# A change to a kernel

A Trainium2 kernel in raw Bass. Each change is traced through the code before it is run; then its result is given, and at the end why.

## The inputs

From the reference program:

~~~python
D_MODEL = 1024
BATCH = 1
SEQ = 512
DEPTH = 1
DEC_BATCH = 8
DEC_SEQ = 1
PAST_LEN = 2048
PAGE_SIZE = 128
MLA_HEADS = 8
MLA_NOPE = 64
MLA_ROPE = 32
MLA_V = 64
MLA_Q_RANK = 384
MLA_KV_RANK = 256
MLA_ROW = MLA_KV_RANK + MLA_ROPE
DSA_HEADS = 8
DSA_KV_HEADS = 2
DSA_HEAD_DIM = 64
DSA_GROUP = DSA_HEADS // DSA_KV_HEADS
IDX_HEADS = 8
IDX_DIM = 64
TOPK_MAX = 256
D_MIX = MLA_HEADS * MLA_V + DSA_HEADS * DSA_HEAD_DIM
N_BUCKETS = 32
MAX_DISTANCE = 128
ROPE_THETA = 10000.0
D_FF = ((8 * D_MODEL + 3 * 256 - 1) // (3 * 256)) * 256
Q_BLOCK = 128
EPS = 1e-6
IN_SPLITS = (MLA_Q_RANK, MLA_KV_RANK, MLA_ROPE,
             DSA_HEADS * DSA_HEAD_DIM, DSA_KV_HEADS * DSA_HEAD_DIM, DSA_KV_HEADS * DSA_HEAD_DIM,
             IDX_HEADS * IDX_DIM, IDX_DIM, IDX_HEADS)
D_IN = sum(IN_SPLITS)
MLA_SCALE = (MLA_NOPE + MLA_ROPE) ** -0.5
DSA_SCALE = DSA_HEAD_DIM ** -0.5
IDX_SCALE = (IDX_DIM * IDX_HEADS) ** -0.5
kernel_name = 'hymba_mla_dsa_adaln_decode_step'
~~~

The reference program's inputs, by name, type and shape:

~~~text
x_prompt: float32 [1, 512, 1024]
x_sample: float32 [8, 1, 1024]
c_prompt: float32 [1, 1024]
c_sample: float32 [8, 1024]
cache_mla: float32 [1, 160, 128, 288]
cache_kv: float32 [1, 160, 128, 2, 2, 64]
cache_idx: float32 [1, 160, 128, 64]
page_table: int32 [8, 16]
rel_bias: float32 [32, 8]
w_ada: float32 [1, 1024, 6144]
b_ada: float32 [1, 6144]
g_norm_mix: float32 [1, 1024]
g_norm_ffn: float32 [1, 1024]
w_in: float32 [1, 1024, 2024]
g_q_lat: float32 [1, 384]
w_uq: float32 [1, 384, 8, 96]
g_kv_lat: float32 [1, 256]
w_ukv: float32 [1, 256, 8, 128]
g_mla_q_nope: float32 [1, 64]
g_mla_q_rope: float32 [1, 32]
g_mla_k_nope: float32 [1, 64]
g_mla_k_rope: float32 [1, 32]
g_dsa_q: float32 [1, 64]
g_dsa_k: float32 [1, 64]
g_out: float32 [1, 1024]
w_out: float32 [1, 1024, 1024]
w_ffn_in: float32 [1, 1024, 5632]
w_ffn_out: float32 [1, 2816, 1024]
~~~

## The kernel

This version passes the check below. Parts that the changes do not touch are left out, as marked.

~~~python
from contextlib import ExitStack
import numpy as np
import concourse.bass as bass
from concourse import mybir
F32 = mybir.dt.float32
F32R = mybir.dt.float32r
I32 = mybir.dt.int32
ALU = mybir.AluOpType
ACT = mybir.ActivationFunctionType
AXX = mybir.AxisListType.X
RMAX = bass.bass_isa.ReduceOp.max
RADD = bass.bass_isa.ReduceOp.add
D, SEQ, NB, PAST, PAGE = 1024, 512, 8, 2048, 128
NPG = PAST // PAGE
H, NOPE, ROPE, VD = 8, 64, 32, 64
QK = NOPE + ROPE
QR, KVR = 384, 256
ROW = KVR + ROPE
HD, IDX = 64, 64
TOPK_P, TOPK_S = min(256, SEQ // 4), min(256, (PAST + 1) // 4)
NBUCK, MAXD = 32, 128
DFF = 2816
EPS = 1e-6
T = SEQ + NB
HT = T // 2
KD = D // 128
KF = DFF // 128
MLA_SCALE = float(QK) ** -0.5
DSA_SCALE = float(HD) ** -0.5
IDX_SCALE = float(IDX * 8) ** -0.5
NEG = -1e30
TAKEN = -3e38
C_KV, C_KR, C_Q, C_K, C_V, C_QI, C_KI, C_WI = 384, 640, 672, 1184, 1312, 1440, 1952, 2016
G_MIX, G_FFN, G_OUT, G_QL, G_KVL, G_Q, G_KN, G_KR, G_DQ, G_DK, N_GAIN = 0, 8, 16, 24, 27, 29, 30, 30, 31, 32, 33
# ... lines 35 to 54 left out
    def bucket(d):
        d = np.maximum(d, 0)
        lr = np.log((np.maximum(d, 16).astype(f) / f(16)).astype(f)) / f(np.log(MAXD / 16))
        large = np.minimum(16 + (lr * f(16)).astype(np.int32), NBUCK - 1)
        return np.where(d < 16, d, large)
# ... lines 60 to 64 left out
    only = np.where(np.arange(128)[:, None] == np.arange(NB)[None, :], 0.0, NEG).astype(f)
    rows = np.arange(128)
    sel = np.zeros((128, 192), f)
# ... lines 68 to 71 left out
    sel[rows, 80] = rows % 8
# ... lines 73 to 76 left out
def units():
    u = [("qlat", 3, 128), ("v", 1, 128), ("kvlat", 2, 128), ("kidx", 1, 128), ("krope", 1, 96)]
    u += [(f"q{t}", 1, 128) for t in range(4)] + [("k", 1, 128)]
    u += [(f"qi{t}", 1, 128) for t in range(4)] + [("widx", 1, 8)]
    u += [(f"qc{h}", 1, QK) for h in range(H)] + [(f"kn{h}", 1, NOPE) for h in range(H)]
    return u
def kind(name):
    return name.rstrip("0123456789")
NORMED = {"qlat", "kvlat", "krope", "q", "k", "qc", "kn"}
ROPED = {"krope", "qc"}
def build(nc, a, o):
    U = units()
    stack = ExitStack()
    with stack as ctx:
        place = {}
        def sb(name, shape, dt=F32):
            place[name] = (nc.sbuf_base + 31) // 32 * 32
            return ctx.enter_context(nc.sbuf_tensor(name, shape, dt))
        def rounded(name, shape):
            return nc.alloc_sbuf_tensor_at(name + "_r", shape, F32R, offset=place[name])
        sems = {}
        def sem(name):
            if name not in sems:
                sems[name] = ctx.enter_context(nc.semaphore(name))
            return sems[name]
# ... lines 102 to 104 left out
        r1 = sb("r1", [128, 8320])
        qiz = sb("qiz", [128, 8, T])
        wring = sb("wring", [128, 5632])
# ... lines 108 to 112 left out
        tok = sb("tok", [128, 5, 608])
# ... lines 114 to 123 left out
        psA = ctx.enter_context(nc.psum_tensor("psA", [128, 2, 2, 512], F32))
        psV = ctx.enter_context(nc.psum_tensor("psV", [128, 2, 2, 512], F32))
        ident, flip, ones = mats[:, 0, :], mats[:, 1, :], mats[:, 2, :]
        block64, block96, rot96 = mats[:, 3, :], mats[0:QK, 4, 0:QK], mats[0:QK, 5, 0:QK]
        qcat, kcat, qz = wide[:, 0:8, :], wide[:, 8:16, :], wide[:, 16:24, :]
        wflat = wide[:].rearrange("p a t -> p (a t)")
# ... lines 130 to 145 left out
        A_XT = [nA + i for i in range(7)]; nA += 7
        A_SS = nA; nA += 1
# ... lines 148 to 157 left out
        A_TOK = nA; nA += 5
        A_WT = nA; nA += 1
        IQ = [(qt, h) for qt in range(1, 4) for h in range(H)]
        A_IQ = nA; nA += len(IQ)
        V_BIAS = nV; nV += 3
        A_VM = nA; nA += 4
        A_QS = nA; nA += 1
        A_UT = nA; nA += 2
        A_AQ = nA; nA += 1
        V_KN = nV; nV += 1
        V_WC = nV; nV += 2
        A_IP = nA; nA += 16
        V_IS = nV; nV += 1
        V_ISW = nV; nV += 1
        AT = [(g, qt, h) for g in range(2) for qt in range(4) for h in range(H)]
        A_PT, V_S = nA, nV
        nA += len(AT); nV += len(AT)
        A_OL = nA; nA += 1
        V_OV = nV; nV += 1
        V_BF = nV; nV += 3
        A_KD, V_SD = nA, nV
        nA += 4 * NB; nV += 2
        V_SN = nV; nV += 1
        A_PD = nA; nA += 3
        A_OD = nA; nA += 1
        A_MIX = nA; nA += 2
        V_OUT = nV; nV += 8
        A_SS2 = nA; nA += 1
        PADA, PADV = nA % 2, nV % 2
        nA += PADA; nV += PADV
        A_G, V_U = nA, nV
        nA += KF; nV += KF
        V_DN = nV; nV += 8
        A_Y = nA; nA += 5
# ... lines 192 to 200 left out
        top8 = sb("top8", [128, 8])
        trev, toep = wring[:, 0:2048], wring[:, 2050:4098]
        by_sample = lambda x: wring[:, x * 136:(x + 1) * 136].rearrange("p (b s) -> p b s", b=NB)
        sct, key_i, key_hi, key_lo, above, equal, before = (by_sample(x) for x in range(7))
        as_int = lambda w: w.bitcast(I32)
        thr, cand, step_up, counts, room = (wring[:, 952 + 8 * x:960 + 8 * x] for x in range(5))
        ends = wring[:, 992:1008]
        earlier = wring[:, 1008:1136]
        totals = psA[:, 0, 1, :]
        ip = r1[:, 3848:5896].rearrange("p (s n) -> p s n", s=2)
        kiT = r1[:, 0:1024].rearrange("p (s n) -> p s n", s=2)
        irel = r1[:, 6144:7168]
        w1 = r1[:, 7168:8320]
        sel = sb("sel", [128, 192])
        selb = sb("selb", [NB, 128])
        ptab = sb("ptab", [128, NB], I32)
# ... lines 217 to 229 left out
        ssnew = sb("ssnew", [NB, 8])
        qflat = qiz[:].rearrange("p a t -> p (a t)")
        bm64, s64, ohf = r1[0:64, 0:2049], r1[0:64, 2049:4098], r1[0:32, 2049:4098]
        qs8 = r1[0:NB, 3072:3840]
        pgs = wflat[:, 0:9216].rearrange("p (s j n) -> p s j n", s=2, j=NPG)
        kx = [psV[:, x, :, 0:260] for x in range(2)]
        lps = [psA[:, x, 0, :] for x in range(2)]
        krps, ropeps, latp = psA[:, 0, 1, :], psA[:, 1, 1, 0:128], psA[:, 1, 1, 0:256]
        sq2 = [wring[:, 3072 + x * 512:3584 + x * 512] for x in range(2)]
        krow, krT, ropeS = wflat[:, 11264:11776], wring[:, 4096:4608], wring[:, 4608:4736]
        heads = lambda w: w.rearrange("p (h d) -> p h d", h=H)
        m8 = lambda x: msk[:, x * 136:(x + 1) * 136].rearrange("p (j h) -> p j h", h=8)
        dots, sums, sfull = [m8(0), m8(1)], [m8(2), m8(3)], [m8(4), m8(5)]
        pm32 = [r1[:, 6208 + x * 544:6752 + x * 544].rearrange("p (j h) -> p j h", h=32) for x in range(2)]
        pm = [w[:, :, 0:8] for w in pm32]
        newp = heads(krF[0:NB, 0:512])
        snew, rnew = small[0:NB, 48:56], small[0:NB, 56:64]
        onlyc = sb("onlyc", [128, NB])
        hstat = sb("hstat", [128, 4, 8])
        kdT = wring[:, 3072:4096].rearrange("p (s n) -> p s n", s=2)
        ptd = wring[:, 4096:5184].rearrange("p (j r) -> p j r", j=17)
        ptb = wring[:, 5184:5456].rearrange("p (s j h) -> p s j h", s=2, j=17)
        olb = r1[:, 4160:6208].rearrange("p (b r) -> p b r", b=NB)
        olT = wflat[:, 11776:11904].rearrange("p (k r) -> p k r", k=2)
        kvp = [w.rearrange("p (j n) -> p j n", j=NPG) for w in (qflat[:, 0:4096], wflat[:, 0:4096], wflat[:, 4608:8704])]
        V_ORDER = (6, 7, 5, 0, 1, 2, 3, 4)
        V_LOADS = [16 * n for n in (3, 3, 2, 4, 4, 3, 5, 5)]
        od = wflat[0:8, 9728:10752].rearrange("p (b n) -> p b n", b=NB)
        odT = wflat[:, 10752:10816].rearrange("p (b h) -> p b h", b=NB)
        mask_rows = nc.dram_tensor("mask_rows", [NB, PAST + 1], F32, kind="Internal").ap()
        toepv = toep.rearrange("p (h n) -> p h n", h=H)
        mixT = hT
        bias_rows = nc.dram_tensor("bias_rows", [8, 384], F32, kind="Internal").ap()
        MQ = {1: (0, 256), 2: (256, 640), 3: (640, 1152)}
        actT = wide[:, 0:KF, :]
        yt = hT[:].rearrange("p a t -> p (a t)")[:, 0:2048].rearrange("p (s n) -> p s n", s=2)
        SPLIT, NT = 4, 8 + 2 * KF
        r1_r, wring_r = rounded("r1", [128, 8320]), rounded("wring", [128, 5632])
        hT_r, qiz_r, wide_r = rounded("hT", [128, KD, T]), rounded("qiz", [128, 8, T]), rounded("wide", [128, 24, T])
        wide_flat_r = wide_r[:].rearrange("p a t -> p (a t)")
        tok_r, wukv_r = rounded("tok", [128, 5 * 608]), rounded("wukv", [128, 2 * H * 128])
        latT_r, kT_r, vT_r = rounded("latT", [128, 2, T]), rounded("kT", [128, T]), rounded("vT", [128, T])
        wtab = r1_r[:, 0:4160].rearrange("p (x l g n) -> p x l g n", x=2, l=2, g=4)
        lhi = [wide_flat_r[:, 9216 + x * 512:9728 + x * 512] for x in range(2)]
        llo = [wide_flat_r[:, 10240 + x * 512:10752 + x * 512] for x in range(2)]
        wraw = [wring[:, s * 1024:(s + 1) * 1024] for s in range(SPLIT)]
        wlow = [wring_r[:, s * 1024:(s + 1) * 1024] for s in range(SPLIT)]
        whigh = [r1_r[:, 5200 + s * 1024:6224 + s * 1024] for s in range(3)] + [wring_r[:, 4096:5120]]
        WD = KF // 2 * 128
        draw = [wring[:, s * WD:(s + 1) * WD] for s in range(SPLIT)]
        dlow = [wring_r[:, s * WD:(s + 1) * WD] for s in range(SPLIT)]
        qizflat_r = qiz_r[:].rearrange("p a t -> p (a t)")
# ... lines 282 to 288 left out
        sa = lambda n: psA[:, n % 2]
        sv = lambda n: psV[:, n % 2]
        a_full, a_free, v_full, v_free = sem("a_full"), sem("a_free"), sem("v_full"), sem("v_free")
        in_loaded, const_loaded, wres_loaded = sem("in_loaded"), sem("const_loaded"), sem("wres_loaded")
        ada_full, ada_part, ada_sum, ada_done, c_zeroed, ada_first = (sem(x) for x in ("ada_full", "ada_part", "ada_sum", "ada_done", "c_zeroed", "ada_first"))
        ada_w = [sem(f"ada_w{s}") for s in range(4)]
        aslot = lambda s: (wflat[:, 0:2048], wflat[:, 2048:4096], wflat[:, 5720:7768],
                           tok[:].rearrange("p a n -> p (a n)")[:, 0:2048])[s].rearrange("p (k n) -> p k n", k=KD)
        win_w = [sem(f"win_w{s}") for s in range(4)]
        c_silu, eps_set, amod_done, hT_scaled, hT_done = sem("c_silu"), sem("eps_set"), sem("amod_done"), sem("hT_scaled"), sem("hT_done")
# ... lines 299 to 317 left out
        smax, gmax, shifted, p_exp, psum_ready, gsum, pm_ready = (sem(x) for x in ("smax", "gmax", "shifted", "p_exp", "psum_ready", "gsum", "pm_ready"))
        lat_pv, lat_out, s64_ready, p64_exp, p64_ready, ptb_ready, d_pv, d_out = (sem(x) for x in (
            "lat_pv", "lat_out", "s64_ready", "p64_exp", "p64_ready", "ptb_ready", "d_pv", "d_out"))
        rows_ready = sem("rows_ready")
        new_score, new_in, cnt_ready, cnt_total = (sem(x) for x in ("new_score", "new_in", "cnt_ready", "cnt_total"))
        totals_read = sem("totals_read")
        STEPS = 32
# ... lines 325 to 327 left out
        down_used, w_high, w_split, x_high, x_split, a_high, a_split = (sem(x) for x in ("down_used", "w_high", "w_split", "x_high", "x_split", "a_high", "a_split"))
        normed = [i for i in range(len(U)) if kind(U[i][0]) in NORMED]
        roped = [i for i in range(len(U)) if kind(U[i][0]) in ROPED]
        UI = {U[i][0]: i for i in range(len(U))}
        def gain_col(name, t):
            k = kind(name)
            c = {"qlat": G_QL + t, "kvlat": G_KVL + t, "krope": G_KR, "q": G_DQ, "k": G_DK, "qc": G_Q, "kn": G_KN}[k]
            return c
        def sp_program(sp):
# ... lines 337 to 354 left out
            def ada_load(c):
                if c >= 4:
                    sp.wait_ge(ada_full, c - 3)
                sp.dma_start(aslot(c % 4), wada[:, :, c * 256:(c + 1) * 256]).then_inc(ada_w[c % 4], 16)
            for c in range(4):
                ada_load(c)
            sp.dma_start(sel[:], a["k_sel"]).then_inc(const_loaded, 16)
            for c in range(4, 8):
                ada_load(c)
# ... lines 364 to 407 left out
            def __init__(self, v):
                self.v, self.n = v, 0
            def __call__(self, ins):
                self.n += 1
                ins.then_inc(dve_chain, 1)
                self.v.wait_ge(dve_chain, self.n)
        def sp_decode(sp):
            sp.wait_ge(new_score, 1)
            sp.dma_start(sct[127:128, :, NPG:NPG + 1], small[0:NB, 32:33], allow_slow_non_contiguous=True).then_inc(new_in, 16)
            sp.wait_ge(top_done, 1)
            sp.dma_start(mask_rows[:, 0:PAST].rearrange("b (p s) -> p b s", s=NPG), sct[:, :, 0:NPG]).then_inc(mask_out, 16)
            sp.dma_start(mask_rows[:, PAST:PAST + 1].rearrange("b (p s) -> p b s", s=1), sct[127:128, :, NPG:NPG + 1],
                         allow_slow_non_contiguous=True).then_inc(mask_out, 16)
            sp.wait_ge(mask_out, 32)
            sp.wait_ge(lat_pv, NB)
            sp.dma_start(ohf, a["k_onehot"][:, 384:384 + PAST + 1]).then_inc(far_loaded, 16)
            sp.wait_ge(v_free, V_BF + 3)
            sp.dma_start(s64, bass.AP(mask_rows.tensor, 0, [[PAST + 1, NB], [0, 8], [1, PAST + 1]])).then_inc(mask_back, 16)
# ... lines 426 to 429 left out
            def load(s, src, col):
                sp.dma_start(pieces(wraw[s]), src[:, :, bass.ds(col, 128)]).then_inc(tail_w[s], 16)
# ... lines 432 to 449 left out
            def load_down(s, m, half):
                sp.dma_start(pieces(draw[s]), wd[:, half * (KF // 2):(half + 1) * (KF // 2), bass.ds(m, 128)]).then_inc(down_w[s], 16)
# ... lines 452 to 468 left out
        def win_count(n):
            c = 0
            for m in range(n % 4, n + 1, 4):
                k = kind(U[win_tiles[m][0]][0])
                c += 4 if k in ("q", "kidx") else 2
            return 16 * c
        def pe_program(pe):
            def sumsq(job, src, need, count):
                if job >= 2:
                    pe.wait_ge(a_free, job - 1)
                pe.wait_ge(need, count)
                for hf in range(2):
                    for k in range(KD):
                        mm = pe.matmul(sa(job)[:, hf, 0:HT], ones, src[:, k, hf * HT:(hf + 1) * HT],
                                       start=(k == 0), stop=(k == KD - 1))
                mm.then_inc(a_full, 1)
# ... lines 485 to 503 left out
            def ada_chunk(c):
                pe.wait_ge(ada_w[c % 4], 16 * (c // 4 + 1))
                if c >= 2:
                    pe.wait_ge(ada_done, c - 1)
                w, out = aslot(c % 4), psV[:, 1, c % 2, 0:256]
                for k in range(KD):
                    q = 32 * (k % 4)
                    mm = pe.matmul(out[q:q + 32], cT[:, k, :], w[:, k, :], start=(k < 4), stop=(k >= 4), skip_group_check=True)
                mm.then_inc(ada_full, 1)
            def ada_turn(c):
                if c == 0:
                    pe.wait_ge(const_loaded, 16)
                pe.wait_ge(ada_part, c + 1)
                for x in range(2):
                    mm = pe.matmul(psV[:, 1, c % 2, 256 + x * 9:265 + x * 9], apart[c % 2][:, x * 128:(x + 1) * 128], strip_sum(),
                                   start=True, stop=True, skip_group_check=True)
                mm.then_inc(ada_sum, 1)
# ... lines 521 to 666 left out
            def idx_product(n):
                b, g = divmod(n, 2)
                pe.wait_ge(a_free, A_IP + n + 1)
                return pe.matmul(sv(V_IS)[:, g, :], w1[:, b * 128:(b + 1) * 128], kiT[:, n % 2, :], start=(b == 0), stop=(b == 7),
                                 skip_group_check=True)
# ... lines 672 to 692 left out
            NA = len(AT)
            for u in range(-1, NA + 2):
# ... lines 695 to 700 left out
                if u % 2 == 1 and 0 < u < NA:
                    pe.wait_ge(cnt_ready, u // 2 + 1)
                    pe.matmul(totals[:, 0:8], ones, counts, start=True, stop=True, skip_group_check=True).then_inc(cnt_total, 1)
                if 1 <= u <= NA:
                    g, qt, h = AT[u - 1]
# ... lines 706 to 723 left out
            pe.matmul(totals[:, 8:16], ones, ends[:, 0:8], start=True, stop=True, skip_group_check=True)
            pe.matmul(totals[:, 16:24], earlier, ends[:, 8:16], start=True, stop=True, skip_group_check=True).then_inc(cnt_total, 1)
            pe_decode(pe)
            pe_tail(pe)
        def pe_decode(pe):
            G = NB * NPG
            def turn(p):
                b, j = divmod(2 * p, NPG)
                if j == 0:
                    pe.wait_ge(mla_pages[b % 2], 16 * (b // 2 + 1))
                if p >= 2:
                    pe.wait_ge(lat_split, p - 1)
                for x in range(2):
                    for k in range(2):
                        c = x * 256 + k * 128
                        mm = pe.transpose(lps[p % 2][:, c:c + 128], pgs[:, b % 2, j + x, k * 128:(k + 1) * 128], ident)
                mm.then_inc(lat_turned, 1)
# ... lines 741 to 756 left out
            def rope_turn(b):
                pe.wait_ge(kr_packed, b + 1)
                if b >= 1:
                    pe.wait_ge(kr_taken, b)
                for c in range(4):
                    mm = pe.transpose(krps[:, c * 128:(c + 1) * 128], krow[:, c * 128:(c + 1) * 128], ident)
                mm.then_inc(kr_turned, 1)
            def rope_product(b):
                pe.wait_ge(kr_taken, b + 1)
                if b >= 2:
                    pe.wait_ge(lat_out, b - 1)
                for c in range(4):
                    mm = pe.matmul(ropeps[:, c * 32:(c + 1) * 32], krT[:, c * 128:(c + 1) * 128], qrope[:, b, :], start=True, stop=True,
                                   skip_group_check=True)
                mm.then_inc(rope_full, 1)
            def weigh(b):
                pe.wait_ge(pm_ready, b + 1)
                pe.wait_ge(rope_taken, min(b + 2, NB))
                for j in range(NPG + 1):
                    rows = pgs[:, b % 2, j, 0:KVR] if j < NPG else tok[:, 4, 0:KVR]
                    q = 32 * (j % 4)
                    mm = pe.matmul(latp[q:q + 32], pm32[b % 2][:, j, :], rows, start=(j < 4), stop=(j > NPG - 4), skip_group_check=True)
                mm.then_inc(lat_pv, 1)
            pe.wait_ge(totals_read, 1)
# ... lines 781 to 800 left out
            for k in range(2):
                for b in range(NB):
                    c = k * 64 + b * 8
                    mm = pe.matmul(sa(n)[:, 0, c:c + 8], olb[:, b, k * 128:(k + 1) * 128], sel[:, 64:72], start=True, stop=True,
                                   skip_group_check=True)
            mm.then_inc(a_full, 1)
            pe.wait_ge(a_free, n + 1)
            pe.wait_ge(v_free, V_OV - 1)
            for h in range(H):
                for k in range(2):
                    mm = pe.matmul(sv(V_OV)[(h % 2) * 64:(h % 2) * 64 + 64, 0, (h // 2) * 8:(h // 2) * 8 + 8],
                                   wukv[:, k, h * 128 + 64:(h + 1) * 128], olT[:, k, :].rearrange("p (b h) -> p h b", b=NB)[:, h, :],
                                   start=(k == 0), stop=(k == 1), skip_group_check=True)
            mm.then_inc(v_full, 1)
            pe.wait_ge(far_loaded, 16)
# ... lines 816 to 826 left out
            def k_turn(b, c4):
                n = A_KD + b * 4 + c4
                pe.wait_ge(kv_rows[b % 3], 16 * (b // 3 + 1))
                pe.wait_ge(a_free, n - 1)
                for x in range(4):
                    mm = pe.transpose(sa(n)[:, 0, x * 128:(x + 1) * 128], kvp[b % 3][:, c4 * 4 + x, 0:128], ident)
                mm.then_inc(a_full, 1)
            def k_product(b, c4):
                n = V_SD + c4 // 2
                if b == 0 and c4 % 2 == 0:
                    pe.wait_ge(v_free, n - 1)
                pe.wait_ge(a_free, A_KD + b * 4 + c4 + 1)
                mm = pe.matmul(sv(n)[0:64, c4 % 2, :], qdz[:, b * 64:(b + 1) * 64], kdT[:, c4 % 2, :], start=(b == 0), stop=(b == 7),
                               skip_group_check=True)
                if b == 7 and c4 % 2 == 1:
                    mm.then_inc(v_full, 1)
# ... lines 843 to 845 left out
                    k_turn(*divmod(x, 4))
                if x >= 1:
                    k_product(*divmod(x - 1, 4))
            pe.wait_ge(v_free, V_SN - 1)
            pe.matmul(sv(V_SN)[0:64, 0, 0:8], qd[:], kT[:, SEQ:T], start=True, stop=True).then_inc(v_full, 1)
            pe.wait_ge(p64_ready, 1)
            for x in range(3):
                n = A_PD + x
                pe.wait_ge(a_free, n - 1)
                if x < 2:
                    for j in range(8):
                        mm = pe.transpose(sa(n)[:, 0, j * 64:(j + 1) * 64], s64[:, (x * 8 + j) * 128:(x * 8 + j + 1) * 128], ident[0:64, 0:64])
                else:
                    mm = pe.transpose(sa(n)[0:NB, 0, 0:64], small[0:64, 0:8], ident[0:64, 0:64])
                mm.then_inc(a_full, 1)
            for t in range(NB):
                par = t % 2
                pe.wait_ge(kv_rows[t % 3], V_LOADS[t])
                pe.wait_ge(ptb_ready, t + 1)
                if t >= 2:
                    pe.wait_ge(d_out, t - 1)
                for j in range(NPG):
                    pe.matmul(psV[0:8, par, 1, 0:128], ptb[:, par, j, :], kvp[t % 3][:, j, 128:256], start=(j == 0), stop=False, skip_group_check=True)
                pe.matmul(psV[0:8, par, 1, 0:128], ptb[0:NB, par, NPG, :], tok[0:NB, 4, 416:544], start=False, stop=True,
                          skip_group_check=True).then_inc(d_pv, 1)
            n = A_OD
            pe.wait_ge(a_free, n - 1)
            pe.wait_ge(d_out, NB)
            for b in range(NB):
                mm = pe.transpose(sa(n)[:, 0, b * 8:b * 8 + 8], od[:, b, :], ident[0:8, 0:8])
            mm.then_inc(a_full, 1)
        def pe_tail(pe):
            for g in range(2):
                n = A_MIX + g
                pe.wait_ge(sq2_written, 4 * g + 4)
                pe.wait_ge(a_free, n - 1)
                for hf in range(2):
                    for k in range(4):
                        mm = pe.matmul(sa(n)[:, hf, 0:HT], ones, sqx[:, 4 * g + k, hf * HT:(hf + 1) * HT], start=(k == 0), stop=(k == 3))
                mm.then_inc(a_full, 1)
            def passes(low, high, src, out, k0=0, nk=KD, last=KD, need=None):
                for k in range(nk):
                    if need is not None and k % need[1] == 0:
                        pe.wait_ge(need[0], need[2] + (k0 + k) // need[1] + 1)
                    xh, xl = src(k0 + k)
                    for w, x in ((high, xh), (high, xl), (low, xh)):
                        for hf in range(2):
                            mm = pe.matmul(out[:, hf, 0:HT], w[:, k, :], x[:, hf * HT:(hf + 1) * HT],
                                           start=(k0 + k == 0 and x is xh and w is high), stop=(k0 + k == last - 1 and w is low),
                                           skip_group_check=True)
                return mm
            proj = lambda k: (xhigh[:, k, :], xlow[:, k, :])
            def out_turn(i, need=None):
                for s in range(4):
                    pe.wait_ge(w_split, i * 4 + (s + 1))
                    pe.wait_ge(v_free, i * 4 + (V_OUT + s - 1))
                    passes(pieces(wlow[s]), pieces(whigh[s]), proj, sv(V_OUT + s), need=need if s == 0 else None).then_inc(v_full, 1)
# ... lines 903 to 917 left out
            def ffn_turn(i, need=None):
                for s in range(4):
                    ring, free, full, base = ((sa(A_G + s // 2), a_free, a_full, A_G), (sv(V_U + s // 2), v_free, v_full, V_U))[s % 2]
                    pe.wait_ge(w_split, i * 4 + (8 + s + 1))
                    pe.wait_ge(free, i * 2 + (base + s // 2 - 1))
                    passes(pieces(wlow[s]), pieces(whigh[s]), proj, ring, need=need if s == 0 else None).then_inc(full, 1)
# ... lines 924 to 927 left out
            def down_turn(i, need=None):
                for s in range(4):
                    m, half = divmod(s, 2)
                    pe.wait_ge(w_split, i * 4 + (NT + s + 1))
                    if half == 0:
                        pe.wait_ge(v_free, i * 2 + (V_DN + m - 1))
                    passes(pieces(dlow[s]), pieces(dhigh[s]), down, sv(V_DN + m), half * (KF // 2), KF // 2, KF,
                           need if m == 0 else None).then_inc((down_used, v_full)[half], 1)
# ... lines 936 to 939 left out
            for t in range(5):
# ... lines 941 to 943 left out
                for k in range(KD):
                    mm = pe.transpose(out[0:w, k * 128:(k + 1) * 128], xT[:, k, t * 128:t * 128 + w], ident)
                mm.then_inc(a_full, 1)
        SQ, s = {}, 0
# ... lines 948 to 951 left out
        def act_program(act):
            A = nc.scalar.activation
# ... lines 954 to 978 left out
            for i in range(len(U) + 1):
# ... lines 980 to 1005 left out
                if i - 1 in A_norm:
# ... lines 1007 to 1013 left out
                    A(halves(sd[0:rows, m % 2, :]), sa(A_norm[i - 1])[0:rows, :, 0:HT], ACT.Sqrt, scale=sc,
                      bias=epsc[0:rows]).then_inc(a_free, 1)
            for t in range(5):
                n = A_TOK + t
# ... lines 1018 to 1020 left out
                A(tok[0:w, t, 256:288], sa(n)[0:w, 0, 256 + 64:256 + 96], ACT.Identity)
                A(tok[0:w, t, 288:608], sa(n)[0:w, 1, 0:320], ACT.Identity).then_inc(a_free, 1)
            act.wait_ge(a_full, A_WT + 1)
            A(wtok[:, 0:4, :], sa(A_WT)[:, 0, 0:32].rearrange("p (t h) -> p t h", t=4), ACT.Identity, scale=IDX_SCALE)
# ... lines 1025 to 1052 left out
            NA = len(AT)
            for u in range(NA + 2):
                if u < NA:
                    g, qt, h = AT[u]
                    W = (qt + 1) * 128
# ... lines 1058 to 1068 left out
                if u >= 3 and u % 2 == 1:
                    g, qt, h = AT[u - 2]
                    pair = (u - 2) // 2
                    act.wait_ge(pv_done, u - 1)
                    A(mixT[:, 4 * g + h // 2, qt * 128:(qt + 1) * 128], psV[:, pair % 2, 1, 0:128], ACT.Identity).then_inc(o_free, 1)
            act_decode(act)
            act_tail(act)
        def act_decode(act):
            A = nc.scalar.activation
            G = NB * NPG
            def rounded_up(p):
                act.wait_ge(lat_turned, p + 1)
                if p >= 2:
                    act.wait_ge(kx_full, 2 * p - 2)
                A(lhi[p % 2], lps[p % 2], ACT.Identity).then_inc(lat_high, 1)
            def square(m):
                act.wait_ge(kx_full, m + 1)
                if m >= 2:
                    act.wait_ge(page_sums, m - 1)
                A(sq2[m % 2].rearrange("p (x n) -> p x n", x=2), kx[m % 2][:, :, 0:256], ACT.Square).then_inc(kx_squared, 1)
            def take_rope(b):
                act.wait_ge(kr_turned, b + 1)
                if b >= 1:
                    act.wait_ge(rope_full, b)
                A(krT, krps, ACT.Identity).then_inc(kr_taken, 1)
            def take_rope_scores(b):
                act.wait_ge(rope_full, b + 1)
                if b >= 1:
                    act.wait_ge(rope_read, b)
                A(ropeS, ropeps, ACT.Identity).then_inc(rope_taken, 1)
            def query_columns(b):
                if b >= 2:
                    act.wait_ge(kx_full, (b - 1) * NPG)
                A(wtab[:, b % 2].rearrange("p l g n -> p (l g) n")[:, :, 256:260],
                  aq[:].bitcast(F32).rearrange("p l (g h b) -> p (l g) h b", h=4, b=NB)[:, :, :, b], ACT.Identity).then_inc(tab_q, 1)
            def roots(b):
                act.wait_ge(page_sums, (b + 1) * NPG)
                A(sums[b % 2][:, 0:NPG], sums[b % 2][:, 0:NPG], ACT.Sqrt, scale=1.0 / NOPE, bias=epsc[:]).then_inc(ss_ready, 1)
            def exps(b):
                act.wait_ge(shifted, b + 1)
                A(pm[b % 2], pm[b % 2], ACT.Exp, scale=MLA_SCALE).then_inc(p_exp, 1)
            def take(b):
                act.wait_ge(lat_pv, b + 1)
                A(olb[:, b, :], latp, ACT.Identity).then_inc(lat_out, 1)
# ... lines 1113 to 1131 left out
                    if j == 3:
                        exps(b - 1)
                    if j == 8:
                        take(b - 1)
            roots(NB - 1)
            exps(NB - 1)
            take(NB - 1)
            act.wait_ge(a_full, A_OL + 1)
            A(olT.rearrange("p k r -> p (k r)"), sa(A_OL)[:, 0, 0:128], ACT.Identity).then_inc(a_free, 1)
            for x in range(32):
                n = A_KD + x
                act.wait_ge(a_full, n + 1)
                A(kdT[:, x % 2, :], sa(n)[:, 0, :], ACT.Identity).then_inc(a_free, 1)
            act.wait_ge(s64_ready, 1)
            A(s64, s64, ACT.Exp, bias=small[0:64, 9:10], accum_out=small[0:64, 10:11]).then_inc(p64_exp, 1)
            for x in range(3):
                act.wait_ge(a_full, A_PD + x + 1)
                dst, rows = (ptd[:, x * 8:x * 8 + 8, :].rearrange("p j r -> p (j r)"), 128) if x < 2 else (ptd[0:NB, 16, :], NB)
                A(dst, sa(A_PD + x)[0:rows, 0, 0:(512 if x < 2 else 64)], ACT.Identity).then_inc(a_free, 1)
            for t, b in enumerate(V_ORDER):
                act.wait_ge(d_pv, t + 1)
                A(od[:, b, :], psV[0:8, t % 2, 1, 0:128], ACT.Identity).then_inc(d_out, 1)
            act.wait_ge(a_full, A_OD + 1)
            A(odT.rearrange("p b h -> p (b h)"), sa(A_OD)[:, 0, 0:64], ACT.Identity).then_inc(a_free, 1)
        def act_tail(act):
            A = nc.scalar.activation
            act.wait_ge(o_free, len(AT) // 2)
            act.wait_ge(mix_s, 1)
            for k in range(KD):
                A(sqx[:, k, :], mixT[:, k, :], ACT.Square).then_inc(sq2_written, 1)
            for g in range(2):
                act.wait_ge(a_full, A_MIX + g + 1)
                A(halves(sd[:, g, :]), sa(A_MIX + g)[:, :, 0:HT], ACT.Sqrt, scale=1.0 / 512, bias=epsc[:]).then_inc(a_free, 1)
            act.wait_ge(x_new, 8)
            for k in range(KD):
                A(sqx[:, k, :], xT[:, k, :], ACT.Square).then_inc(sq2_written, 1)
            act.wait_ge(a_full, A_SS2 + 1)
            A(halves(sd[:, 0, :]), sa(A_SS2)[:, :, 0:HT], ACT.Sqrt, scale=1.0 / D, bias=epsc[:]).then_inc(a_free, 1)
            for k in range(KD):
                act.wait_ge(h2_scaled, k + 1)
                A(hT[:, k, 0:SEQ], hT[:, k, 0:SEQ], ACT.Identity, bias=modT[:, 24 + k, 0:1]).then_inc(h2_done, 1)
            if PADA:
                act.wait_ge(a_full, A_SS2 + 2)
                A(stat[0:1, 0, 0:1], sa(A_SS2 + 1)[0:1, 0, 0:1], ACT.Identity).then_inc(a_free, 1)
            with act.Fori(0, KF // 2) as i:
                for s in range(2):
                    act.wait_ge(a_full, i * 2 + (A_G + s + 1))
                    A(actT[:, bass.ds(i * 2 + s, 1), :].rearrange("p a (h t) -> p (a h) t", h=2), sa(A_G + s)[:, :, 0:HT],
                      ACT.Silu).then_inc(a_free, 1)
            for t in range(5):
                n, w = A_Y + t, (128 if t < 4 else NB)
                act.wait_ge(a_full, n + 1)
                if t >= 2:
                    act.wait_ge(y_stored[t % 2], 16 * (t // 2))
                A(yt[0:w, t % 2, :], sa(n)[0:w].rearrange("p b n -> p (b n)"), ACT.Identity).then_inc(a_free, 1)
        def dve_program(v):
# ... lines 1188 to 1191 left out
            def ada_sums(c):
                v.wait_ge(ada_full, c + 1)
                v.tensor_copy(apart[c % 2], psV[:, 1, c % 2, 0:256]).then_inc(ada_part, 1)
            def ada_bias(c):
                v.wait_ge(ada_sum, c + 1)
                v.tensor_tensor(modT[:, 2 * c:2 * c + 2, :], psV[:, 1, c % 2, 256:274].rearrange("p (m c) -> p m c", m=2),
                                bT[:, 2 * c:2 * c + 2].unsqueeze(2).broadcast_to([128, 2, 9]), ALU.add).then_inc(ada_done, 1)
            def mod_gain(w, sc, done):
                v.wait_ge(ada_done, done)
                link(v.scalar_tensor_tensor(amod[:, w], modT[:, sc:sc + 8, :], 1.0,
                                            gT[:, w * 8:w * 8 + 8].unsqueeze(2).broadcast_to([128, 8, 9]), ALU.add, ALU.mult))
# ... lines 1203 to 1215 left out
            for i in range(len(U) + 2):
# ... lines 1217 to 1226 left out
                if i - 1 in A_norm:
                    name, nt, rows = U[i - 1]
                    k = kind(name)
                    j = int(name[-1]) if name[-1].isdigit() else 0
                    m = normed.index(i - 1)
                    v.wait_ge(a_free, A_norm[i - 1] + 1)
                    r = sd[0:rows, m % 2, :]
                    link(v.reciprocal(r, r))
                    for t in range(nt):
                        g = gT[0:rows, gain_col(name, t):gain_col(name, t) + 1]
                        if k == "q":
                            for p0, hh in ((0, j), (64, j + 4)):
# ... lines 1239 to 1242 left out
                        else:
# ... lines 1244 to 1247 left out
                            else:
                                src = raw[0:rows, m % 2, :]
                                dst = {"krope": krF[:], "k": kT[:], "qc": qcat[0:QK, j, :]}[k]
                            ins = v.scalar_tensor_tensor(dst, src, g, r, ALU.mult, ALU.mult)
# ... lines 1252 to 1289 left out
            v.wait_ge(ptab_loaded, 128)
            v.tensor_scalar(rows_of[:], ptab[:], 8.0, sel[:, 80:81], ALU.mult, ALU.add).then_inc(rows_ready, 1)
            link(v.memset(w1, 0.0))
            v.memset(ptd[:, NPG, :], 0.0)
# ... lines 1294 to 1309 left out
            v.wait_ge(v_free, V_WC + 1)
            v.tensor_scalar(wz[:], sel[:, 0:64], small[:, 8:9], None, ALU.mult).then_inc(wz_ready, 1)
            v.tensor_tensor(irel[:, 0:64].rearrange("p (h b) -> p h b", h=H), qiz[:, :, SEQ:T],
                            kidxT[:, SEQ:T].unsqueeze(1).broadcast_to([128, H, NB]), ALU.mult).then_inc(pn_ready, 1)
# ... lines 1314 to 1344 left out
            def top_rounds():
                for qt in range(1, 4):
                    m0, m1 = MQ[qt]
                    for r in range(TOPK_P // 8):
                        link(v.max(top8[:], msk[:, m0:m1]))
                        link(v.match_replace(msk[:, m0:m1], top8[:], msk[:, m0:m1], TAKEN))
                        yield
                    link(v.tensor_scalar(msk[:, m0:m1], msk[:, m0:m1], TAKEN / 2, NEG, ALU.is_gt, ALU.mult))
# ... lines 1353 to 1397 left out
            NA = len(AT)
            for u in range(NA + 1):
                if u < NA:
                    g, qt, h = AT[u]
                    n, W, c = V_S + u, (qt + 1) * 128, u % 3
                    S = sS[:, c, 0:W]
# ... lines 1404 to 1434 left out
        def dve_decode(v, link):
            G = NB * NPG
            def table(x):
                w = wukv[:].rearrange("p k (h d) -> p (k h) d", h=H)[:, :, 0:NOPE].rearrange("p (g h) d -> p g h d", g=4)
                high, low = (wtab[:, x, l, :, 0:256].rearrange("p g (h d) -> p g h d", h=4) for l in range(2))
                v.tensor_copy(high, w).then_inc(tab_high, 1)
                v.wait_ge(tab_high, x + 1)
                v.tensor_tensor(low, w, high.bitcast(F32), ALU.subtract).then_inc(tab_done, 1)
            def low_part(p):
                v.wait_ge(lat_high, p + 1)
                v.tensor_tensor(llo[p % 2], lps[p % 2], lhi[p % 2].bitcast(F32), ALU.subtract).then_inc(lat_split, 1)
            def page(m):
                b, j = divmod(m, NPG)
                v.wait_ge(kx_squared, m + 1)
                v.tensor_copy(dots[b % 2][:, j, :].rearrange("p (x h) -> p x h", x=2), kx[m % 2][:, :, 256:260]).then_inc(kx_dotted, 1)
                v.tensor_reduce(sums[b % 2][:, j, :], heads(sq2[m % 2]), AXX, ALU.add).then_inc(page_sums, 1)
            def scores(b):
                par = b % 2
                v.wait_ge(ss_ready, b + 1)
                link(v.reciprocal(sums[par][:, 0:NPG], sums[par][:, 0:NPG]))
                link(v.tensor_tensor(dots[par][:, 0:NPG], dots[par][:, 0:NPG], sums[par][:, 0:NPG], ALU.mult))
                v.wait_ge(rope_taken, b + 1)
                v.tensor_scalar(sfull[par][0:NB, NPG], snew, onlyc[0:NB, b:b + 1], None, ALU.add)
                v.tensor_tensor(sfull[par][:, 0:NPG], dots[par][:, 0:NPG], ropeS.rearrange("p (j h) -> p j h", h=8), ALU.add).then_inc(rope_read, 1)
                v.wait_ge(rope_read, b + 1)
                v.tensor_reduce(hstat[:, 0, :], sfull[par].rearrange("p j h -> p h j"), AXX, ALU.max).then_inc(smax, 1)
            def shift(b):
                v.wait_ge(gmax, b + 1)
                v.tensor_tensor(pm[b % 2], sfull[b % 2], hstat[:, 1, :].unsqueeze(1).broadcast_to([128, NPG + 1, 8]), ALU.subtract).then_inc(shifted, 1)
            def row_sums(b):
                v.wait_ge(p_exp, b + 1)
                v.tensor_reduce(hstat[:, 2, :], pm[b % 2].rearrange("p j h -> p h j"), AXX, ALU.add).then_inc(psum_ready, 1)
            def normalise(b):
                v.wait_ge(gsum, b + 1)
                link(v.reciprocal(hstat[:, 3, :], hstat[:, 3, :]))
                v.tensor_tensor(pm[b % 2], pm[b % 2], hstat[:, 3, :].unsqueeze(1).broadcast_to([128, NPG + 1, 8]), ALU.mult).then_inc(pm_ready, 1)
            v.wait_ge(pv_done, len(AT))
            table(0)
# ... lines 1473 to 1489 left out
            for step in (scores, shift, row_sums, normalise):
                step(NB - 1)
            v.wait_ge(v_full, V_OV + 1)
            v.tensor_copy(mixT[:, 0:4, SEQ:T], sv(V_OV)[:, 0, 0:32].rearrange("p (k b) -> p k b", k=4)).then_inc(v_free, 1)
            for x in range(3):
                n = V_BF + x
# ... lines 1496 to 1521 left out
            link(v.tensor_scalar(s64, s64, small[0:64, 12:13], None, ALU.mult))
            v.tensor_scalar(small[0:64, 0:8], sel[0:64, 72:80], s64[:, PAST:PAST + 1], None, ALU.mult).then_inc(p64_ready, 1)
            split_tile(v, 0, 0)
            split_tile(v, 0, 1)
# ... lines 1526 to 1531 left out
        def split(v, raw, low, high, need, count, n):
            v.wait_ge(need, count)
            v.tensor_copy(high, raw).then_inc(w_high, 1)
            v.wait_ge(w_high, n + 1)
            v.tensor_tensor(low, raw, high.bitcast(F32), ALU.subtract).then_inc(w_split, 1)
        def split_tile(v, i, s):
            split(v, wraw[s], wlow[s], whigh[s], tail_w[s], i * 16 + 16, i * 4 + s)
        def split_down(v, i, s):
            split(v, draw[s], dlow[s], dhigh[s], down_w[s], i * 16 + 16, i * 4 + (NT + s))
        def split_input(v, n, k):
            v.tensor_copy(xhigh[:, k:k + 4, :], hT[:, k:k + 4, :]).then_inc(x_high, 1)
            v.wait_ge(x_high, n + 1)
            v.tensor_tensor(xlow[:, k:k + 4, :], hT[:, k:k + 4, :], xhigh[:, k:k + 4, :].bitcast(F32), ALU.subtract).then_inc(x_split, 1)
        def dve_tail(v, link):
# ... lines 1546 to 1553 left out
            def add_gated(slot, m, gate, count, s):
                x = xT[:, bass.ds(m, 1), :].rearrange("p a t -> p (a t)")
                gt = modT[:, bass.ds(m + gate, 1), :].rearrange("p a c -> p (a c)")
                v.wait_ge(v_full, count)
                v.scalar_tensor_tensor(x[:, 0:HT], slot[:, 0, 0:HT], gt[:, 0:1], x[:, 0:HT], ALU.mult, ALU.add)
                v.scalar_tensor_tensor(x[:, HT:SEQ], slot[:, 1, 0:SEQ - HT], gt[:, 0:1], x[:, HT:SEQ], ALU.mult, ALU.add)
                v.tensor_tensor(gated[:, s, :], slot[:, 1, SEQ - HT:HT], gt[:, 1:9], ALU.mult).then_inc(v_free, 1)
                v.wait_ge(v_free, count)
                v.tensor_tensor(x[:, SEQ:T], x[:, SEQ:T], gated[:, s, :], ALU.add).then_inc(x_new, 1)
# ... lines 1563 to 1574 left out
            def gate_turn(i, ahead):
                for s in range(2):
                    if s == 0 or ahead:
                        for c in range(2):
                            split_tile(v, i + (2 + (s + 1) // 2), (s + 1) % 2 * 2 + c)
                    v.wait_ge(v_full, i * 2 + (V_U + s + 1))
                    v.wait_ge(a_free, i * 2 + (A_G + s + 1))
                    t = actT[:, bass.ds(i * 2 + s, 1), :].rearrange("p a (h t) -> p (a h) t", h=2)
                    v.tensor_tensor(t, t, sv(V_U + s)[:, :, 0:HT], ALU.mult).then_inc(v_free, 1)
            with v.Fori(0, KF // 2 - 1) as i:
                gate_turn(i, True)
            gate_turn(KF // 2 - 1, False)
            v.wait_ge(v_free, V_U + KF)
            v.wait_ge(tokens_stored, 16 * 15)
# ... lines 1589 to 1595 left out
            def down_turn(i, ahead):
                for s in range(4):
                    if s < 2 or ahead:
                        split_down(v, i + (s + 2) // 4, (s + 2) % 4)
                    if s % 2 == 1:
                        add_gated(sv(V_DN + s // 2), i * 2 + s // 2, 40, i * 2 + (V_DN + s // 2 + 1), s // 2)
            with v.Fori(0, 3) as i:
                down_turn(i, True)
            down_turn(3, False)
        def modulate(v, link, w):
            v.wait_ge(a_free, (A_SS, A_SS2)[w] + 1)
# ... lines 1607 to 1617 left out
        def pool_program(g):
            g.memset(tok[:, 4, :], 0.0).then_inc(zeroed, 1)
            g.wait_ge(a_full, A_XT[6] + 1)
            g.memset(qiz[:], 0.0)
            g.memset(qz, 0.0).then_inc(zeroed, 1)
            for t in range(5):
# ... lines 1624 to 1630 left out
                for (c0, c1), dst in zip(((0, 288), (288, 544), (544, 608)), outs):
                    g.dma_start(dst, tok[0:w, t, c0:c1]).then_inc(tokens_stored, 16)
            def fetch(dst, name, width, b, done):
                n = a[name].shape[1]
                src = bass.AP(a[name].tensor, 0, [[16 * width, n * 8], [1, 16 * width]])
                g.indirect_dma_start(out=dst, out_offset=None, in_=src,
                                     in_offset=bass.IndirectOffsetOnAxis(ap=rows_of[:, b:b + 1], axis=0)).then_inc(done, 16)
# ... lines 1638 to 1643 left out
            mla_rows = lambda b: fetch(pgs[:, b % 2].rearrange("p j n -> p (j n)"), "cache_mla", ROW, b, mla_pages[b % 2])
            kv_rows_of = lambda b, s: fetch(kvp[s].rearrange("p j n -> p (j n)"), "cache_kv", 256, b, kv_rows[s])
            g.wait_ge(v_full, V_S + len(AT) // 2)
            mla_rows(0)
# ... lines 1648 to 1651 left out
            def head_max(b):
                g.wait_ge(smax, b + 1)
                g.partition_all_reduce(hstat[:, 1, :], hstat[:, 0, :], 128, RMAX).then_inc(gmax, 1)
            def head_sum(b):
                g.wait_ge(psum_ready, b + 1)
                g.partition_all_reduce(hstat[:, 3, :], hstat[:, 2, :], 128, RADD).then_inc(gsum, 1)
            def pack_rope(b):
                g.wait_ge(mla_pages[b % 2], 16 * (b // 2 + 1))
                if b >= 1:
                    g.wait_ge(kr_turned, b)
                g.tensor_copy(krow.rearrange("p (j d) -> p j d", j=NPG), pgs[:, b % 2, :, KVR:ROW]).then_inc(kr_packed, 1)
            pack_rope(0)
            for b in range(NB):
                if b + 1 < NB:
                    pack_rope(b + 1)
                head_max(b)
                head_sum(b)
                if 1 <= b + 1 < NB - 1:
                    g.wait_ge(lat_pv, b + 1)
                    mla_rows(b + 2)
                if b == NB - 2:
                    g.wait_ge(lat_pv, b + 1)
                    kv_rows_of(1, 1)
            g.wait_ge(lat_pv, NB)
            for b in range(2, NB):
                if b >= 3:
                    g.wait_ge(a_full, A_KD + 4 * b - 8)
                kv_rows_of(b, b % 3)
            g.wait_ge(a_free, A_PD + 3)
            for t, b in enumerate(V_ORDER):
                if t >= 2:
                    g.wait_ge(d_pv, t - 1)
                g.tensor_copy(ptb[:, t % 2], ptd[:, :, b * 8:b * 8 + 8]).then_inc(ptb_ready, 1)
                if 1 <= t and t + 2 < NB:
                    g.wait_ge(d_pv, t)
                    kv_rows_of(V_ORDER[t + 2], (t + 2) % 3)
            g.wait_ge(tokens_stored, 16 * 15)
        block = ctx.enter_context(nc.Block())
        block.sync(lambda e: sp_program(e))
        block.tensor(lambda e: pe_program(e))
        block.scalar(lambda e: act_program(e))
        block.vector(lambda e: dve_program(e))
        block.gpsimd(lambda e: pool_program(e))
_INS = ["x_prompt", "x_sample", "c_prompt", "c_sample", "cache_mla", "cache_kv", "cache_idx", "page_table",
        "rel_bias", "w_ada", "b_ada", "g_norm_mix", "g_norm_ffn", "w_in", "g_q_lat", "w_uq", "g_kv_lat", "w_ukv",
        "g_mla_q_nope", "g_mla_q_rope", "g_mla_k_nope", "g_mla_k_rope", "g_dsa_q", "g_dsa_k", "g_out", "w_out",
        "w_ffn_in", "w_ffn_out"]
_OUTS = [("y_p", (1, SEQ, D)), ("y_s", (NB, 1, D)),
         ("mla_p", (1, 1, SEQ, ROW)), ("kv_p", (1, 1, SEQ, 2, 2, HD)), ("idx_p", (1, 1, SEQ, IDX)),
         ("mla_s", (1, NB, 1, ROW)), ("kv_s", (1, NB, 1, 2, 2, HD)), ("idx_s", (1, NB, 1, IDX))]
def kernel(**inputs):
    import concourse.bacc as _bacc
    from concourse.bass_utils import run_bass_kernel_spmd as _run
    nc = _bacc.Bacc("TRN2", target_bir_lowering=False, num_devices=1)
    arrays = {name: np.ascontiguousarray(inputs[name]) for name in _INS}
    arrays.update(shape_constants())
    ins = {k: nc.dram_tensor(k, v.shape, mybir.dt.from_np(v.dtype), kind="ExternalInput").ap() for k, v in arrays.items()}
    outs = {k: nc.dram_tensor(k, shape, F32, kind="ExternalOutput").ap() for k, shape in _OUTS}
    build(nc, ins, outs)
    r = _run(nc, [arrays], core_ids=[0])
    return tuple(r.results[0][k] for k, _ in _OUTS)
~~~

## The check

Each version is built for the chip and then run in the instruction-level simulator with its race detector on. The run must end, and the outputs must be finite and agree with the reference within bounds. A version can fail by a data race, a semaphore race, a deadlock, NaN or inf, wrong values, a read of memory that it has not written, or a refusal by the build. The simulator fills memory that was never written with NaN and refuses most reads of bytes that still belong to an earlier tile.

## Change 1, to the kernel above

~~~diff
--- before.py
+++ after.py
@@ -248,13 +248,13 @@
         hstat = sb("hstat", [128, 4, 8])
         kdT = wring[:, 3072:4096].rearrange("p (s n) -> p s n", s=2)
         ptd = wring[:, 4096:5184].rearrange("p (j r) -> p j r", j=17)
-        ptb = wring[:, 5184:5456].rearrange("p (s j h) -> p s j h", s=2, j=17)
         olb = r1[:, 4160:6208].rearrange("p (b r) -> p b r", b=NB)
         olT = wflat[:, 11776:11904].rearrange("p (k r) -> p k r", k=2)
         kvp = [w.rearrange("p (j n) -> p j n", j=NPG) for w in (qflat[:, 0:4096], wflat[:, 0:4096], wflat[:, 4608:8704])]
         V_ORDER = (6, 7, 5, 0, 1, 2, 3, 4)
         V_LOADS = [16 * n for n in (3, 3, 2, 4, 4, 3, 5, 5)]
-        od = wflat[0:8, 9728:10752].rearrange("p (b n) -> p b n", b=NB)
+        ptb = wflat[:, 10816:11904].rearrange("p (s j h) -> p s j h", s=2, j=17)
+        od = wflat[:, 9728:10752].rearrange("p (b n) -> p b n", b=NB)
         odT = wflat[:, 10752:10816].rearrange("p (b h) -> p b h", b=NB)
         mask_rows = nc.dram_tensor("mask_rows", [NB, PAST + 1], F32, kind="Internal").ap()
         toepv = toep.rearrange("p (h n) -> p h n", h=H)
@@ -864,15 +864,17 @@
                 pe.wait_ge(ptb_ready, t + 1)
                 if t >= 2:
                     pe.wait_ge(d_out, t - 1)
-                for j in range(NPG):
-                    pe.matmul(psV[0:8, par, 1, 0:128], ptb[:, par, j, :], kvp[t % 3][:, j, 128:256], start=(j == 0), stop=False, skip_group_check=True)
-                pe.matmul(psV[0:8, par, 1, 0:128], ptb[0:NB, par, NPG, :], tok[0:NB, 4, 416:544], start=False, stop=True,
-                          skip_group_check=True).then_inc(d_pv, 1)
+                for j in range(NPG + 1):
+                    q, rows = 32 * (j % 4), (128 if j < NPG else NB)
+                    values = kvp[t % 3][:, j, 128:256] if j < NPG else tok[0:NB, 4, 416:544]
+                    mm = pe.matmul(psV[q:q + 32, par, 1, 0:128], ptb[0:rows, par, j, :], values, start=(j < 4), stop=(j > NPG - 4),
+                                   skip_group_check=True)
+                mm.then_inc(d_pv, 1)
             n = A_OD
             pe.wait_ge(a_free, n - 1)
             pe.wait_ge(d_out, NB)
             for b in range(NB):
-                mm = pe.transpose(sa(n)[:, 0, b * 8:b * 8 + 8], od[:, b, :], ident[0:8, 0:8])
+                mm = pe.matmul(sa(n)[:, 0, b * 8:b * 8 + 8], od[:, b, :], sel[:, 64:72], start=True, stop=True, skip_group_check=True)
             mm.then_inc(a_full, 1)
         def pe_tail(pe):
             for g in range(2):
@@ -1150,7 +1152,7 @@
                 A(dst, sa(A_PD + x)[0:rows, 0, 0:(512 if x < 2 else 64)], ACT.Identity).then_inc(a_free, 1)
             for t, b in enumerate(V_ORDER):
                 act.wait_ge(d_pv, t + 1)
-                A(od[:, b, :], psV[0:8, t % 2, 1, 0:128], ACT.Identity).then_inc(d_out, 1)
+                A(od[:, b, :], psV[:, t % 2, 1, 0:128], ACT.Identity).then_inc(d_out, 1)
             act.wait_ge(a_full, A_OD + 1)
             A(odT.rearrange("p b h -> p (b h)"), sa(A_OD)[:, 0, 0:64], ACT.Identity).then_inc(a_free, 1)
         def act_tail(act):
@@ -1677,11 +1679,13 @@
                 if b >= 3:
                     g.wait_ge(a_full, A_KD + 4 * b - 8)
                 kv_rows_of(b, b % 3)
+            g.wait_ge(v_full, V_OV + 1)
+            g.memset(ptb[:, :, :, 8:32], 0.0)
             g.wait_ge(a_free, A_PD + 3)
             for t, b in enumerate(V_ORDER):
                 if t >= 2:
                     g.wait_ge(d_pv, t - 1)
-                g.tensor_copy(ptb[:, t % 2], ptd[:, :, b * 8:b * 8 + 8]).then_inc(ptb_ready, 1)
+                g.tensor_copy(ptb[:, t % 2, :, 0:8], ptd[:, :, b * 8:b * 8 + 8]).then_inc(ptb_ready, 1)
                 if 1 <= t and t + 2 < NB:
                     g.wait_ge(d_pv, t)
                     kv_rows_of(V_ORDER[t + 2], (t + 2) % 3)
~~~

### Trace

**Step 1. The hunks.**
- Names: `ptb` moves from `wring[:, 5184:5456]` (8 columns per j) to `wflat[:, 10816:11904]`. `od` grows from 8 to 128 partitions at the same columns.
- `pe_decode`, value product: 17 matmuls write four 32-row strips of `psV[q:q+32, par, 1, 0:128]`, and the increment on `d_pv` is kept.
- `pe_decode`, A_OD: eight transposes become matmuls of `od[:, b, :]` with `sel[:, 64:72]`.
- `act_decode`: `od[:, b, :]` is read from all 128 partitions of `psV`.
- `pool_program`: a wait on `v_full >= V_OV + 1`, a memset of `ptb[:, :, :, 8:32]`, and a copy into columns 0:8.

**Step 2. Shape and extent of `ptb`.** 11904 - 10816 = 1088 = 2 × 17 × 32, so h is 32. Slot 0 is 10816:11360 and slot 1 is 11360:11904. `wide` has 24 × 520 = 12480 columns, so the slice is inside. `od` ends at 10752 and `odT` holds 10752:10816, so `ptb` touches neither. No allocation grows.

**Step 3. Does `ptb` land on live data?** Printed names in its range:
- `llo[1]` is 10752:11264, `krow` is 11264:11776 and `olT` is 11776:11904.
- `olT` covers slot 1 from j = 13 (11360 + 416 = 11776). Its reader is the V_OV product, whose last matmul carries `mm.then_inc(v_full, 1)`.
- The memset comes after `g.wait_ge(v_full, V_OV + 1)`. PE matmuls complete in program order, so the reads of `olT`, and the earlier ones of `llo[1]` and `krow`, are over by then.
- ACT's write of `olT` is ordered too: PE waits `a_free` at `n + 1` before V_OV.
- - DVE's write of `llo[1]` reaches PE through `lat_split`, and Pool's write of `krow` reaches PE through `kr_packed`.

The copies into 0:8 follow this wait on Pool as well. Every overlap listed here is closed by the new wait. Aliases in omitted lines are not assumed.

**Step 4. Can the new wait hang Pool?** Before it, the loop for b = 3..7 waits `a_full` at `A_KD + 4 * b - 8`, the last being A_KD + 20. Those increments come after V_OV in PE's program: A_OL, then V_OV, then the key turns. The new wait is therefore already met on arrival. `v_full` is raised only by PE in the printed code and is never cleared, so no other increment can meet it. It adds no cycle.

**Step 5. Are the zeros visible to PE?** The memset has no increment. The next copy on Pool increments `ptb_ready`, and PE waits `ptb_ready >= t + 1`. The Trainium skill's GPSIMD page warns that the Q7 cores are not ordered against each other, although core k serves its own 16 partitions of every instruction. The copy's increment needs all eight cores, and each core reaches the copy only after its share of the memset. Memset and copy also write disjoint columns. Columns 8:32 are cleared once for both slots and nothing rewrites them. Both accesses are in SBUF, legal for GpSimd.

**Step 6. The value product by hand.**
- t = 0, par = 0: j = 0,1,2,3 go to q = 0,32,64,96 with start. j = 4..12 accumulate. j = 13,14,15 stop strips 32,64,96. j = 16 has q = 0, K = 8, stop. Strip 0 receives j = 0,4,8,12,16.
- The left operand is `[128, 32]`, or `[8, 32]` at j = 16, and the right is `[128, 128]`, or `tok[0:NB, 4, 416:544]` = `[8, 128]`. Both start at partition 0, and the output is `[32, 128]`.

Does a start clear a neighbour's sum? The Trainium skill's PSUM page puts the zero region at one bank by the written quadrants, and each start writes its own quadrant. No earlier sum is cleared. All 17 terms are counted once.

**Step 7. Bank order.** Bank `psV[:, par, 1]` was written before only in partitions 0:8; now all four quadrants are.
- Previous users include `sv(V_SD)[0:64, c4 % 2, :]`, read by DVE before its softmax. PE waits `p64_ready >= 1`, set after the normalised `s64`. Older DVE reads of `kx` precede that too.
- ACT's squares of `kx` precede its own later `a_free` increments, on which PE waits.
- t = 2 reuses par 0 after `d_out >= 1`; t = 7 reuses par 1 after `d_out >= 6`, the copy of t = 5.
- While ACT reads par 0, PE writes par 1, a different bank.

No collision follows.

**Step 8. `ptb` slots and pages.** Pool at t = 2 waits `d_pv >= 1` before overwriting slot 0, and at t = 7 waits `d_pv >= 6`. `d_pv` sits on j = 16, the last matmul of the turn, so every strip has been read. Page refills at t = 1..5 wait `d_pv >= t`, and `V_LOADS` is unchanged. The new j order alters none of these counts.

**Step 9. `od` on 128 partitions.** Columns 9728:10752 also hold parts of `lhi` and `llo[0]`. ACT writes `od` only after `d_pv`, which PE raises long after the latent products read those. ACT reads `psV[:, t % 2, 1, 0:128]`: four strips of 32 rows, all written, so no unwritten word is read. PE waits `d_out >= 8` before reading `od`.

**Step 10. Does `sel[:, 64:72]` sum the strips?** The rows that build `sel` are partly left out. Printed `weigh` produces the same layout, 32-row strips with q = 32(j % 4), `take` copies all 128 rows into `olb`, and the A_OL product multiplies `olb` by `sel[:, 64:72]` to give 8 head columns. The selector must add rows h, 32 + h, 64 + h and 96 + h to head h. In `od`, rows 8:32 of every strip are products with zeros. The result is `[128, 8]` at `b * 8`, exactly where the transpose put it. The rounding path remains fp32.

**Step 11. A_OD flags.** Each matmul uses start on eight disjoint columns of one bank. A later start clears bits, not data, and nothing accumulates there. The A bank's reuse wait `a_free >= n - 1` is untouched. The copy into `odT` reads columns 0:64 over 128 rows, all written.

**Step 12. Later writers.** ACT squares into `sqx` only after its A_OD copy, hence after the last reads of `ptb` and `od`. `actT` covers 0:11440 and is written after the output phase. Parts of `pe_decode`, `dve_decode`, `sp_tail` and the homes of `sqx` and `xlow` are left out and are not guessed at.

**Step 13. Weighing.** No printed line yields a fault. The riskiest new access is the memset over `olT` and `krow`, closed by `g.wait_ge(v_full, V_OV + 1)`. Next is the 128-row read of PSUM, closed by the four started strips and the zeroed columns. The forecast is a pass, with the remaining doubt on omitted aliases in `wide`.

Verdict before the run: it passes the check (chance of passing: 88 in 100).

### Result

The version passed the check. It also gave the right result on a Trainium2 chip.

## Why change 1 passed

A near version failed with a data race:

~~~text
RaceCondition: Single-core race (core 0)
WRITE(r1) without proper synchronization with prior op READ(r1_r_49) which is DVE instruction #1306, but this WRITE is only synchronized with DVE instructions through #1304.
Prior Instruction I-10843 : DVE TensorTensor wait:S[w_high]>=1 out=[dt.float32r@wring_r_50_set:[[5632, 128], [1, 1024]]] in=[dt.float32@wring_set:[[5632, 128], [1, 1024]], dt.float32@r1_r_49_set+5200:[[8320, 128], [1, 1024]]] op=AluOpType.subtract  update:S[w_split]++1
Current Instruction I-11604 :  PL TensorCopy wait:S[a_free]>=220 out=[dt.float32@r1_set+6208:[[8320, 128], [32, 17], [1, 8]]] in=[dt.float32@wring_set+4144:[[5632, 128], [64, 17], [1, 8]]]  update:S[ptb_ready]++1
~~~

From that version to this one:

~~~diff
--- before.py
+++ after.py
@@ -254,4 +254,5 @@
         V_ORDER = (6, 7, 5, 0, 1, 2, 3, 4)
         V_LOADS = [16 * n for n in (3, 3, 2, 4, 4, 3, 5, 5)]
+        ptb = wflat[:, 10816:11904].rearrange("p (s j h) -> p s j h", s=2, j=17)
         od = wflat[:, 9728:10752].rearrange("p (b n) -> p b n", b=NB)
         odT = wflat[:, 10752:10816].rearrange("p (b h) -> p b h", b=NB)
@@ -867,5 +868,5 @@
                     q, rows = 32 * (j % 4), (128 if j < NPG else NB)
                     values = kvp[t % 3][:, j, 128:256] if j < NPG else tok[0:NB, 4, 416:544]
-                    mm = pe.matmul(psV[q:q + 32, par, 1, 0:128], pm32[par][0:rows, j, :], values, start=(j < 4), stop=(j > NPG - 4),
+                    mm = pe.matmul(psV[q:q + 32, par, 1, 0:128], ptb[0:rows, par, j, :], values, start=(j < 4), stop=(j > NPG - 4),
                                    skip_group_check=True)
                 mm.then_inc(d_pv, 1)
@@ -1679,9 +1680,11 @@
                     g.wait_ge(a_full, A_KD + 4 * b - 8)
                 kv_rows_of(b, b % 3)
+            g.wait_ge(v_full, V_OV + 1)
+            g.memset(ptb[:, :, :, 8:32], 0.0)
             g.wait_ge(a_free, A_PD + 3)
             for t, b in enumerate(V_ORDER):
                 if t >= 2:
                     g.wait_ge(d_pv, t - 1)
-                g.tensor_copy(pm[t % 2], ptd[:, :, b * 8:b * 8 + 8]).then_inc(ptb_ready, 1)
+                g.tensor_copy(ptb[:, t % 2, :, 0:8], ptd[:, :, b * 8:b * 8 + 8]).then_inc(ptb_ready, 1)
                 if 1 <= t and t + 2 < NB:
                     g.wait_ge(d_pv, t)
~~~

The delicate point is where the widened `ptb` lives. DVE runs `split_tile(v, 0, 0)` straight after the increment of `p64_ready`. Its subtract reads `whigh[0]`, r1 columns 5200:6224. Pool's first copy waits only `a_free >= A_PD + 3` (220 in the message). That chain reaches back through PE to `p64_ready` and not to the split.

The near version copied into `pm[0]`, which starts at r1 6208. Its j = 0 block, 6208:6216, lies inside `whigh[0]`. The message names exactly this pair: the DVE subtract is #1306, while Pool is synchronized only through #1304, likely the `p64_ready` instruction.

Here `ptb = wflat[:, 10816:11904]` shares nothing with the printed split buffers, which lie in r1 and wring, so the missing order does not matter. The new home has earlier users of its own, among them `llo[1]`, `krow` and `olT`. `g.wait_ge(v_full, V_OV + 1)` states that the memset comes after PE's last read of `olT`; Pool's earlier wait on `a_full` at `A_KD + 20` already implies that order, since PE raises that count after V_OV. Dropping that wait was not run.

The deciding rule comes from the code and the message: an overlapping write must be ordered by a semaphore after the other engine's access, and a wait covers only what precedes the increment.

The trace in hindsight. The decisive step is 3, which maps the new range and closes `olT` with the `V_OV` wait. It never says what DVE does meanwhile, namely the early splits, and its list omits `qz`, `wflat` 8320:12480, whose readers are in left-out lines.

Step 7 is false in "was written before only in partitions 0:8": only the old value product was that narrow. `sv(V_SD)[0:64, c4 % 2, :]` writes 64 partitions of those banks, and `kx` spans all 128. The waits it cites still hold.

Step 10 rested on the left-out `sel` rows. The right values settle that the selector sums the strips. The pass leaves no simulator fault from the omitted aliases in `wide` (step 13), and the chip run gave the right result.

To carry over. When a scratch buffer moves into reused memory, list every alias of the new columns, including work another engine starts early for the next phase, and check that the writer's wait covers each last access.
